# A change to a kernel

A Trainium2 kernel in raw Bass. Each change is traced through the code before it is run; then its result is given, and at the end why.

## The inputs

From the reference program:

~~~python
D_MODEL = 1024
BATCH = 1
SEQ = 256
DEPTH = 1
CHUNK = 64
ATT_HEADS = 8
HEAD_DIM = 64
ATT_WIDTH = ATT_HEADS * HEAD_DIM
LRU_WIDTH = D_MODEL - ATT_WIDTH
LRU_BLOCKS = 8
LRU_BLOCK_DIM = LRU_WIDTH // LRU_BLOCKS
CONV_WIDTH = 4
LRU_C = 8.0
Q_BLOCK = 128
N_GROUPS = 4
EXPERTS_PER_GROUP = 8
TOP_K_INNER = 2
D_EXPERT = 256
RMS_EPS = 1e-6
IN_SIZES = (ATT_WIDTH, ATT_WIDTH, ATT_WIDTH, ATT_HEADS, LRU_WIDTH, LRU_WIDTH)
IN_COLS = sum(IN_SIZES)
DEPTH_2 = 4
N_MIXERS = 3
D_FF = 2816
NORM_EPS = 1e-6
HALF_STEP = 0.5
ML_HEADS = 4
ML_DQK = D_MODEL // 8
ML_DV = D_MODEL // 4
ML_CHUNK = 64
ML_CONV = 4
ML_GATE_CAP = 15.0
ML_IN = 2 * ML_HEADS * ML_DQK + 2 * ML_HEADS * ML_DV + 2 * ML_HEADS
RW_HEAD = 64
RW_HEADS = D_MODEL // RW_HEAD
RW_LORA_W = 64
RW_LORA_A = 64
RW_LORA_G = 128
RW_LN_EPS = 64e-5
RT_HEADS = 4
RT_DK = D_MODEL // RT_HEADS
RT_DV = 2 * RT_DK
RT_CHUNK = 128
RT_ROPE_BASE = 10000.0
RT_IN = 2 * RT_HEADS * RT_DK + 2 * RT_HEADS * RT_DV
F32 = jnp.float32
def setup_inputs(seed=0):
    out = dict(first_inputs(seed))
    for name, value in second_inputs(seed + 1).items():
        if name != "x":
            out[name + "_2"] = value
    return out
def setup_inputs(seed=0):
    import zlib
    import numpy as np
    out = dict(_drawn_inputs(seed))
    spreads = {}
    factors = {'b_a': 8.0, 'b_x': 4.278, 'b_group': 2.821}
    for name, (base, spread) in spreads.items():
        noise = np.random.default_rng([zlib.crc32(name.encode()), seed]).standard_normal(out[name].shape)
        drawn = base * np.exp(spread * noise) if base else spread * noise
        out[name] = jnp.asarray(drawn.astype(out[name].dtype))
    for name, factor in factors.items():
        out[name] = (out[name] * factor).astype(out[name].dtype)
    return out
~~~

## The kernel

This version passes the check below. Parts that the changes do not touch are left out, as marked.

~~~python
from contextlib import ExitStack
import concourse.bass as bass
import numpy as np
from concourse import mybir
F32, F32R, I32 = mybir.dt.float32, mybir.dt.float32r, mybir.dt.int32
ACT, ALU = mybir.ActivationFunctionType, mybir.AluOpType
AX = mybir.AxisListType.X
P, T, D = 128, 256, 1024
KT, TT = D // P, T // P
RING, BANKS = 3, 4
PW = 256
EPS = 1e-6
# ... lines 13 to 16 left out
GROUPS, PER_GROUP = 4, 8
EXPERTS = GROUPS * PER_GROUP
D_FF, DEPTH_2 = 2816, 4
FF_UNITS = D_FF // PW
ML_HEADS, ML_DK, ML_DV = 4, 128, 256
RT_HEADS, RT_DK, RT_DV = 4, 256, 512
RW_HEADS, RW_N, RW_CHUNK = 16, 64, 64
# ... lines 24 to 31 left out
VEC_TILES = -(-VEC_ROWS // P)
# ... lines 33 to 74 left out
class Counts:
# ... lines 76 to 80 left out
        self.norms = 0
        self.lows = 0
        self.x_stats = 0
        self.sums = 0
        self.adds = 0
        self.gain = 0
        self.hi = 0
        self.hidden = 0
        self.end = "load"
        self.times = 1.0
        self.late = []
    @property
    def quarter(self):
        return 4 * self.x if self.end in ("plain", "norm") else 4 * (self.x - 1)
    def crossed(self):
        if self.end in ("plain", "norm"):
            self.x += 1
            self.sums += 1
        if self.end == "norm":
            self.adds += 1
            self.gain += 1
# ... lines 102 to 108 stand in the diff
        self.end, self.times, self.late = kind, times, [self.p - 2, self.p - 1]
    def units(self, n):
        self.p += 3 * n
        self.n += 2 * n
# ... lines 113 to 115 left out
def block_kernel(nc, d, out, consts, decays):
    ctx = ExitStack()
    with ctx:
        def sem(name):
            return ctx.enter_context(nc.semaphore(name))
# ... lines 121 to 127 left out
        X = sb("X", [P, TT, D])
        act_at = top[0]
        act_hi = sb("act_hi", [P, KT, T], F32R)
        act_lo = sb("act_lo", [P, KT, T], F32R)
# ... lines 132 to 137 left out
        gain = sb("gain", [P, D])
        vecs = sb("vecs", [P, VEC_TILES * P])
# ... lines 140 to 146 left out
        rstd = sb("rstd", [P, 4])
# ... lines 148 to 150 left out
        scratch = sb("scratch", [P, TT, D])
        silu_out = sb("silu_out", [P, 2, 2 * T])
        gated = sb("gated", [P, 2, 2 * T])
        diag = gated[:, 0, 0:TT * P].rearrange("p (t c) -> p t c", t=TT)
# ... lines 155 to 164 left out
        bank = [ctx.enter_context(nc.psum_tensor(f"bank{i}", [P, 512], F32)) for i in range(BANKS)]
        acc = [ctx.enter_context(nc.psum_tensor(f"acc{i}", [P, 512], F32)) for i in range(BANKS)]
# ... lines 167 to 170 left out
        evacuated = [sem(f"evacuated{i}") for i in range(BANKS)]
        acc_done = sem("acc_done")
        acc_scaled = sem("acc_scaled")
        acc_summed = sem("acc_summed")
        acc_rstd = sem("acc_rstd")
        x_loaded = sem("x_loaded")
        x_quarter = sem("x_quarter")
        x_summed_act, x_summed_dve = sem("x_summed_act"), sem("x_summed_dve")
        x_rstd = sem("x_rstd")
# ... lines 180 to 186 stand in the diff
        weighted = sem("weighted")
        small_loaded = sem("small_loaded")
        consts_loaded = sem("consts_loaded")
        setup_pe, setup_dve, setup_act = sem("setup_pe"), sem("setup_dve"), sem("setup_act")
        own_act = own_dve = own_pool = None
# ... lines 192 to 214 left out
        def col_view(slot, cols=PW, rows=P):
# ... lines 216 to 218 left out
        def act_split(act, slot, loads, used, size=KT * PW, rows=P):
            act.wait_ge(raw_loaded[slot], 16 * loads)
            if used is not None:
                act.wait_ge(tensor_done, used)
            act.activation(w_hi[0:rows, slot, 0:size], raw[0:rows, slot, 0:size], ACT.Copy).then_inc(hi_made, 1)
        def dve_split(dve, p, slot, size=KT * PW, rows=P):
            dve.wait_ge(hi_made, p + 1)
            dve.tensor_tensor(w_lo[0:rows, slot, 0:size], raw[0:rows, slot, 0:size],
                              w_hi[0:rows, slot, 0:size].bitcast(F32), ALU.subtract).then_inc(lo_made, 1)
        ODD = {}
        def loads(q):
            return q // RING + 1 - (EXPERTS if q >= MOE_PANEL + 3 * EXPERTS else 0)
# ... lines 231 to 234 left out
        def dve_ahead(dve, p):
            q = p + RING
            if q < TOTAL_PANELS:
                dve_split(dve, q, q % RING, *ODD.get(q, ()))
        def pe_result_free(pe, n):
            if n >= BANKS:
                pe.wait_ge(evacuated[n % BANKS], n // BANKS)
        def wait_evacuated(eng, n):
            eng.wait_ge(evacuated[n % BANKS], n // BANKS + 1)
# ... lines 244 to 247 left out
        def pe_columns_T(pe, b, slot, hi=act_hi, lo=act_lo, wait=None):
# ... lines 249 to 256 left out
        def pe_columns_tok(pe, b, slot, hi=act_hi, lo=act_lo):
            for t in range(TT):
                for k in range(KT):
                    w, tok = slice(k * PW, k * PW + PW), slice(t * P, t * P + P)
# ... lines 261 to 263 left out
        def pe_narrow(pe, n, a, cols):
            pe_result_free(pe, n)
            for t in range(TT):
                for k in range(KT):
                    tok = slice(t * P, t * P + P)
# ... lines 269 to 272 left out
        def pe_rows(pe, slot, k0, start, hi=mix_hi, lo=mix_lo):
            for k in range(2):
                for t in range(TT):
                    for half in range(2):
                        w, tok = slice(k * D + half * 512, k * D + half * 512 + 512), slice(t * P, t * P + P)
# ... lines 278 to 280 left out
        def pe_last_rows(pe, panels, ready):
            for t in range(TT):
                tok = slice(t * P, t * P + P)
# ... lines 284 to 286 left out
                for k in range(2):
                    for half in range(2):
                        w = slice(k * D + half * 512, k * D + half * 512 + 512)
                        last = split_product(pe, acc[2 * t + half][:, :], hi[:, k0 + k, tok], lo[:, k0 + k, tok],
# ... lines 291 to 293 left out
                slot, hi, lo, k0 = panels[1]
                if t == 0:
                    ready(1)
                for half in range(2):
                    for k in range(2):
                        w = slice(k * D + half * 512, k * D + half * 512 + 512)
# ... lines 300 to 307 stand in the diff
                columns(pe, n % BANKS, p % RING, **(more if j == 0 else {})).then_inc(tensor_done, 1)
        def wait_x(eng, c, t, half):
            if c.end == "load":
                eng.wait_ge(x_loaded, 16)
# ... lines 312 to 367 stand in the diff
                        dve.wait_ge(tensor_done, c.e)
# ... lines 369 to 408 stand in the diff
                own_pool(pool.tensor_scalar(msq[:, out:out + 1], ssq[:, a:a + 1], ssq[:, a + 1:a + 2], eps, ALU.add, ALU.add))
                pool.tensor_tensor(rstd[:, out:out + 1], msq[:, out:out + 1], exponent[:, 0:1], ALU.pow).then_inc(ready, 1)
            for t in range(TT):
                if c.end == "norm":
                    pool.wait_ge(acc_summed, 4 * c.adds + 2 * t + 2)
                    rstd_of(2 * t, t, EPS / c.times ** 2, acc_rstd)
                    if not norm:
                        continue
                pool.wait_ge(x_summed_act, 2 * c.x_stats + t + 1)
                pool.wait_ge(x_summed_dve, 2 * c.x_stats + t + 1)
                rstd_of(4 + 2 * t, 2 + t, EPS, x_rstd)
# ... lines 420 to 444 stand in the diff
                pool.wait_ge(x_quarter, 4 * c.x)
            pool.dma_start(gain[:, :], src.partition_broadcast(P)).then_inc(gain_loaded, 16)
        def loops(c, units):
            return (units - 1) // 2 - units % 2
        def sp_units(sp, c, units, gate, up, down):
            p0 = c.p
            for j, src in enumerate((gate(0), up(0))):
                sp_panel(sp, p0 + j, (p0 + j) % RING, [(col_view((p0 + j) % RING), src)])
            with sp.Fori(0, loops(c, units)) as i:
                for h in range(2):
                    for j, (src, view) in enumerate(((gate, col_view), (up, col_view), (down, row_view))):
                        off = 2 + 3 * h + j
                        u = 2 * i + h + (1 if j < 2 else 0)
                        sp_panel(sp, 6 * i + (p0 + off), (p0 + off) % RING, [(view((p0 + off) % RING), src(u))])
            tail = p0 + 2 + 6 * loops(c, units)
            for un in range(1 + 2 * loops(c, units), units):
                for j, (src, view, u) in enumerate(((gate, col_view, un), (up, col_view, un),
                                                    (down, row_view, un - 1))):
# ... lines 463 to 476 stand in the diff
            def down(p, off, i2, u_mod, start):
                pe.wait_ge(lo_made, p + 1)
                pe.wait_ge(hidden_ready, i2)
                pe_rows(pe, (p0 + off) % RING, 2 * u_mod, start).then_inc(tensor_done, 1)
            def step(i, h, start):
                off = 2 + 3 * h
                pair(6 * i + (p0 + off), off, i)
                down(6 * i + (p0 + off + 2), off + 2, 2 * i + (c.hidden + h + 1), h, start)
            pair(p0, 0, 0, first=True)
            step(0, 0, True)
            step(0, 1, False)
            with pe.Fori(1, loops(c, units)) as i:
                for h in range(2):
                    step(i, h, False)
            tail = 2 + 6 * loops(c, units)
            for un in range(1 + 2 * loops(c, units), units):
                pair(p0 + tail, tail, 0)
                if un < units - 1:
                    down(p0 + tail + 2, tail + 2, c.hidden + un, (un - 1) % 2, False)
                tail += 3
            def ready(i):
                pe.wait_ge(lo_made, p0 + tail + i)
                pe.wait_ge(hidden_ready, c.hidden + units - 1 + i)
            pe_last_rows(pe, [((p0 + tail - 1 + i) % RING, mix_hi, mix_lo, 2 * ((units + i) % 2)) for i in range(2)], ready)
        def act_units(act, c, units):
            p0, r0, e0 = c.p, c.n, c.e
            def silu(u, h, off, i):
                r = r0 + 2 * u
                act.wait_ge(tensor_done, 6 * i + (e0 + off + 1))
                act.activation(silu_out[:, h, :], bank[r % BANKS][:, :], ACT.Silu).then_inc(evacuated[r % BANKS], 1)
            def cast(u, h, i):
                r = r0 + 2 * u + 1
                act.wait_ge(evacuated[r % BANKS], i + (r // BANKS + 1))
                act.activation(mix_hi[:, 2 * h:2 * h + 2, :].rearrange("p a b -> p (a b)"), gated[:, h, :],
                               ACT.Copy).then_inc(hi_done, 1)
# ... lines 512 to 535 left out
        def dve_units(dve, c, units):
            p0, r0, hi0, e0 = c.p, c.n, c.hi, c.e
            def gate(un, h, i, off):
                r = r0 + 2 * un
                b, b2 = r % BANKS, (r + 1) % BANKS
                dve.wait_ge(evacuated[b], i + (r // BANKS + 1))
                dve.wait_ge(tensor_done, 6 * i + (e0 + off + 2))
                dve.tensor_tensor(gated[:, h, :], silu_out[:, h, :], bank[b2][:, :],
                                  ALU.mult).then_inc(evacuated[b2], 1)
            def low(h, u):
                dve.wait_ge(hi_done, u + (hi0 + 1))
                dve.tensor_tensor(mix_lo[:, 2 * h:2 * h + 2, :].rearrange("p a b -> p (a b)"), gated[:, h, :],
                                  mix_hi[:, 2 * h:2 * h + 2, :].rearrange("p a b -> p (a b)").bitcast(F32),
                                  ALU.subtract).then_inc(hidden_ready, 1)
# ... lines 550 to 583 left out
        for name, (first, rows) in VEC.items():
# ... lines 585 to 606 left out
        def act_setup(act):
            act.dma_start(X[:, :, :], d["x"][0].rearrange("(t p) c -> p t c", p=P)).then_inc(x_loaded, 16)
            act.dma_start(con[:, :], consts).then_inc(consts_loaded, 16)
            act.wait_ge(setup_dve, 2)
            for dst, src in small_loads:
                act.dma_start(dst, src).then_inc(small_loaded, 16)
            act.wait_ge(small_loaded, 16 * len(small_loads))
            act.activation(narrow_hi[:, :, :], narrow[:, :, :], ACT.Copy).then_inc(setup_act, 1)
            for p in range(RING):
                act_split(act, p, 1, None)
        def dve_setup(dve):
# ... lines 618 to 621 left out
            dve.tensor_tensor(narrow_lo[:, :, :], narrow[:, :, :], narrow_hi[:, :, :].bitcast(F32),
                              ALU.subtract).then_inc(setup_dve, 1)
            dve.wait_ge(setup_pe, 1)
            dve.tensor_copy(vecs[:, :], acc[0][:, 0:VEC_TILES * P]).then_inc(setup_dve, 1)
# ... lines 626 to 660 left out
        def pool_att(pool, c):
# ... lines 662 to 671 left out
            c.ends("plain")
        A_ORDER = [("f", 0), ("c", 0)] + [("lru", j) for j in range(4)]
        for h in range(ATT_HEADS + 2):
            if h < ATT_HEADS:
                A_ORDER.append(("scores", h))
            if 1 <= h <= ATT_HEADS:
                A_ORDER.append(("turn", h - 1))
            if h >= 2 and h % 2 == 1:
# ... lines 680 to 688 stand in the diff
            pe_project(pe, c, 4, pe_columns_T)
            c.p += 4; c.n += 4; c.e += 4
            for key, j in A_RES.items():
                kind, h = key
                n = c.n + j
                b = bank[n % BANKS]
                if kind == "f":
                    pe_narrow(pe, n, 0, 8)
                    continue
                pe_result_free(pe, n)
# ... lines 699 to 708 left out
                elif kind == "scores":
# ... lines 710 to 714 left out
                    for t, cols, at in ((1, T, 0), (0, P, T)):
                        dst, q = b[:, at:at + cols], qz[:, h, t * P:t * P + P]
# ... lines 717 to 723 left out
                else:
                    for h2 in range(2):
                        head = 2 * h + h2
                        wait_evacuated(pe, c.n + A_RES[("turn", head)])
                        dst = b[64 * h2:64 * h2 + 64, :]
# ... lines 729 to 746 left out
        def act_att(act, c):
# ... lines 748 to 750 left out
            for j, (part, half) in enumerate(A_PANELS):
# ... lines 752 to 768 left out
                last.then_inc(evacuated[(c.n + j) % BANKS], 1)
# ... lines 770 to 775 left out
            act.activation(lf_b[:, :, :], lf_b[:, :, :], ACT.Exp, scale=-1.0).then_inc(forget, 1)
# ... lines 777 to 781 left out
            act.activation(sp_[:, 1, :], sp_[:, 0, :], ACT.Exp, scale=-1.0).then_inc(lru_exp, 1)
# ... lines 783 to 803 left out
                    act.wait_ge(tensor_done, c.e + A_RES[("turn", h - 2)] + 1)
# ... lines 805 to 813 left out
                act.wait_ge(tensor_done, c.e + A_RES[("turn", h)] + 1)
# ... lines 815 to 828 left out
        def dve_att(dve, c):
# ... lines 830 to 890 left out
            def dve_values(pair):
                n = c.n + A_RES[("values", pair)]
                dve.wait_ge(mixed_hi, pair + 1)
                dve.tensor_tensor(mix_lo[:, pair, :], bank[n % BANKS][:, 0:T], mix_hi[:, pair, :].bitcast(F32),
                                  ALU.subtract).then_inc(evacuated[n % BANKS], 1)
            for h in range(ATT_HEADS):
# ... lines 897 to 906 left out
                for t, cols, at in ((1, T, 0), (0, P, T)):
                    p = probs[:, h % 2, at:at + cols]
                    dve.tensor_scalar(p, p, sums[:, h, t:t + 1], None, ALU.mult).then_inc(probs_scaled, 1)
# ... lines 910 to 980 left out
        def sp_moe(sp, c):
# ... lines 982 to 986 left out
            first = [sp.value_load(g_id[0:1, r:r + 1], min_val=0, max_val=GROUPS - 1) * PER_GROUP for r in range(GROUPS)]
            for (kind, u), p in MOE_PAN.items():
                at = (p - MOE_PANEL) % RAW_RING
                if p >= MOE_PANEL + RAW_RING:
                    sp.wait_ge(lo_made, p - (RAW_RING - 1))
                src = flat[kind][bass.ds(first[u // PER_GROUP] + u % PER_GROUP, 1)].rearrange("a p k c -> p (a k) c")
# ... lines 993 to 1005 stand in the diff
                return bank[N[key] % BANKS]
            def gather(r, half):
                b = result("gather", r, half)
                pe.wait_ge(take_made, r)
                for k in range(4):
                    for t in range(TT):
                        col = (4 * half + k) * P
                        last = pe.matmul(b[:, k * P:k * P + P], X[:, t, col:col + P], moe_take[:, r - 1, t, :],
# ... lines 1014 to 1046 left out
            def columns(kind, u):
# ... lines 1048 to 1050 left out
                if u < DENSE:
                    pe_columns_T(pe, N[kind, u] % BANKS, slot).then_inc(tensor_done, 1)
                    return
                r, dst = u // PER_GROUP - 1, part[u % 2][:, PW * (kind == "U"):PW * (kind == "U") + PW]
# ... lines 1055 to 1059 left out
            def turn(u):
                pe.wait_ge(product_ready, u - DENSE + 1)
                for m in range(2):
                    last = pe.transpose(part[u % 2][:, m * P:m * P + P], gated[:, u % 2, m * P:m * P + P], ident)
                last.then_inc(tensor_done, 1)
# ... lines 1065 to 1082 left out
            def scatter(r):
                for t in range(TT):
                    for half in range(2):
                        if t == 0:
                            pe.wait_ge(out_lo, 2 * (r - 1) + half + 1)
                        to, cols = moe_back[:, r - 1, t * P:t * P + P], slice(half * 512, half * 512 + 512)
                        pe.matmul(acc[2 * t + half][:, :], to, moe_xhi[:, r - 1, cols], start=False, stop=False)
                        last = pe.matmul(acc[2 * t + half][:, :], to, moe_xlo[:, r - 1, cols], start=False, stop=r == 3)
                        if r == 3:
                            last.then_inc(tensor_done if t == half == 1 else acc_done, 1)
# ... lines 1093 to 1123 left out
        def act_moe(act, c):
# ... lines 1125 to 1141 left out
            def gather(r, half):
                b = got("gather", r, half)
                for j in range(4):
                    k = 4 * half + j
                    last = act.activation(moe_xhi[:, r - 1, k * P:k * P + P], b[:, j * P:j * P + P], ACT.Copy,
                                          scale=vecs[:, g + k:g + k + 1])
# ... lines 1148 to 1206 left out
        def dve_moe(dve, c):
# ... lines 1208 to 1337 left out
            def hidden_lo(u):
                h = u % 2
                dve.wait_ge(hi_done, hi0 + u + 1)
                if u < DENSE:
                    dve.tensor_tensor(mix_lo[:, 2 * h:2 * h + 2, :].rearrange("p a b -> p (a b)"), gated[:, h, :],
                                      mix_hi[:, 2 * h:2 * h + 2, :].rearrange("p a b -> p (a b)").bitcast(F32),
                                      ALU.subtract).then_inc(hidden_ready, 1)
                else:
                    dve.tensor_tensor(mix_lo[:, 2 * h:2 * h + 2, 0:P], part[h][:, 0:2 * P].rearrange("p (a b) -> p a b", a=2),
                                      mix_hi[:, 2 * h:2 * h + 2, 0:P].bitcast(F32), ALU.subtract).then_inc(hidden_ready, 1)
            def outputs(u):
                r = u // PER_GROUP - 1
                for half in range(2):
                    cols = slice(half * 512, half * 512 + 512)
                    dve.wait_ge(out_hi, 2 * r + half + 1)
                    dve.tensor_tensor(moe_xlo[:, r, cols], outs[half][:, :], moe_xhi[:, r, cols].bitcast(F32),
                                      ALU.subtract).then_inc(out_lo, 1)
# ... lines 1355 to 1395 left out
        def dve_final(dve, c):
            dve_cross(dve, c)
            dve.wait_ge(gain_loaded, 16 * (c.gain + 1))
            for t in range(TT):
                dve.wait_ge(x_rstd, 2 * (c.x_stats - 1) + t + 1)
                for half in range(2):
                    cols = slice(half * 512, half * 512 + 512)
                    dve.scalar_tensor_tensor(X[:, t, cols], X[:, t, cols], rstd[:, 2 + t:3 + t], gain[:, cols],
                                             ALU.mult, ALU.mult).then_inc(x_quarter, 1)
            c.x += 1; c.gain += 1
        def norm_col(l, j):
            return VEC["norm_g"][0] + (l * 6 + j) * 8
        def sp_ffn(sp, c, l, half):
            gu = d["ffn_w_gu_2"][l, half].rearrange("(k p) c -> p k c", p=P)
            down = d["ffn_w_down_2"][l, half].rearrange("(u k p) c -> u p k c", p=P, k=2)
            at = lambda u, first: gu[:, :, bass.ds(u * PW + first, PW)] if not isinstance(u, int) else \
                gu[:, :, u * PW + first:u * PW + first + PW]
# ... lines 1413 to 1421 stand in the diff
            act_cross(act, c, norm_col(l, 4 * half))
            act_units(act, c, FF_UNITS)
            c.units(FF_UNITS)
            c.ends("norm", 0.5)
        def dve_ffn(dve, c, l, half):
            dve_cross(dve, c, norm_col(l, 4 * half))
            dve_units(dve, c, FF_UNITS)
            c.units(FF_UNITS)
# ... lines 1430 to 1444 left out
        def pe_out_panels(pe, c, panels, ready, src):
# ... lines 1446 to 1450 left out
            def last_ready(i):
                pe.wait_ge(lo_made, c.p + panels - 1 + i)
# ... lines 1453 to 1475 left out
            for j in range(4):
                p = c.p + 12 + j
                sp_panel(sp, p, p % RING, [(row_view(p % RING), w[j])])
# ... lines 1479 to 1487 stand in the diff
            pe_project(pe, c, 4, pe_columns_T)
            c.p += 4; c.n += 4; c.e += 4
            for key, j in ML_RES.items():
                n = c.n + j
                b = bank[n % BANKS]
                if key == "if":
                    pe_narrow(pe, n, 44 + 8 * r, 8)
                    continue
                pe_result_free(pe, n)
# ... lines 1497 to 1546 left out
            pe_out_panels(pe, c, 4, lambda j: ml_dve.wait(pe, f"low{j}", r), lambda j: (mix_hi, mix_lo, 2 * j))
            c.hi += 4
            c.ends("norm")
        def act_ml(act, c, r):
            act_cross(act, c, norm_col(3 * r, 2))
            for j in range(12):
# ... lines 1553 to 1563 left out
                last.then_inc(evacuated[n % BANKS], 1)
# ... lines 1565 to 1730 left out
            for j in range(8):
                p = c.p + 24 + j
                sp_panel(sp, p, p % RING, [(row_view(p % RING), w[j])])
# ... lines 1734 to 1742 stand in the diff
            pe_project(pe, c, 8, pe_columns_T)
            c.p += 8; c.n += 8; c.e += 8
            for key, j in RT_RES.items():
                n = c.n + j
                b = bank[n % BANKS]
                pe_result_free(pe, n)
# ... lines 1749 to 1778 left out
            pe_out_panels(pe, c, 8, lambda j: rt_dve.wait(pe, f"low{j}"), lambda j: rt_out(2 * j))
            c.hi += 8
            c.ends("norm")
        def act_rt(act, c):
# ... lines 1783 to 1785 left out
            for j in range(24):
# ... lines 1787 to 1790 left out
                if 8 <= j < 16:
                    act.activation(rt_v[:, :, (j - 8) * PW:(j - 7) * PW], pair,
                                   ACT.Copy).then_inc(evacuated[n % BANKS], 1)
                elif j >= 16:
                    act.activation(rt_g[:, 2 * j - 32:2 * j - 30, :], pair, ACT.Silu).then_inc(evacuated[n % BANKS], 1)
                act_ahead(act, c.p + j, c.e + j)
            c.p += 24; c.n += 24; c.e += 24
            def outputs(h):
                for i in range(2):
                    wait_evacuated(act, c.n + RT_RES[f"turn{h}{i}"])
                    hi, lo, k = rt_out(4 * h + 2 * i)
                    act.activation(hi[:, k:k + 2, :], rt_g[:, 4 * h + 2 * i:4 * h + 2 * i + 2, :],
                                   ACT.Copy).then_inc(hi_done, 1)
# ... lines 1804 to 1821 left out
        def dve_rt(dve, c):
# ... lines 1823 to 1844 left out
            for j in range(24):
                if j < 8:
# ... lines 1847 to 1854 left out
                    dst = (rt_q, rt_k)[j // 4]
# ... lines 1856 to 1910 left out
        L, CHUNKS = RW_CHUNK, T // RW_CHUNK
# ... lines 1912 to 2000 left out
        def pe_rw(pe, c):
# ... lines 2002 to 2076 left out
            for ch in range(CHUNKS):
                tok = slice(ch * L, ch * L + L)
# ... lines 2079 to 2120 left out
            def turn(*part):
                b = B("turn", *part)
                rw_dve.wait(pe, ("scale", *part))
                k0, k1 = rw_cols(part)
                for k, rows in each(k0, k1):
                    last = pe.matmul(b[rows, k * L:k * L + L], rw_Y[rows, part[0], k * L:k * L + L], ident[rows, rows],
                                     start=True, stop=True)
                done(last)
# ... lines 2129 to 2170 left out
        def act_rw(act, c):
            late, p0 = c.late, c.p
# ... lines 2173 to 2180 left out
            def high(x, quarters=range(4)):
                i = RW_MIXES.index(x)
                if i >= 2 and 0 in quarters:
                    act.wait_ge(tensor_done, E[{"a": ("k", 3), "g": ("l1", "w"), "r": ("l1", "a"), "v": ("l1", "g")}[x]])
                for q in quarters:
                    act.wait_ge(rw_mixed, 4 * i + q + 1)
                    act.activation(rw_set(x)[0][:, 2 * q:2 * q + 2, :], rw_s0[:, 2 * q:2 * q + 2, :],
                                   ACT.Copy).then_inc(rw_mhi, 1)
# ... lines 2189 to 2247 left out
            for j in range(4):
# ... lines 2249 to 2256 left out
                elif j == 1:
                    rw_act.done(act.activation(rw_end[:, :, :], rw_w[:, :, L - 1::L], ACT.Exp, scale=-KAPPA), "end")
                    rw_act.wait(act, "end")
# ... lines 2260 to 2276 left out
            def square(*part):
                k0, k1 = rw_cols(part)
                cols = slice(k0 * L, k1 * L)
# ... lines 2280 to 2287 left out
            for ch in range(CHUNKS):
                for half in range(2):
                    act.wait_ge(tensor_done, E["rhs", ch, half])
                    cols = slice(256 * half, 256 * half + 256)
                    rw_act.done(act.activation(rw_rhs[:, cols], acc[half][:, 0:256], ACT.Copy), ("rhs", ch, half))
                for half in range(2):
                    b = got("u", ch, half)
                    cols = slice(256 * half, 256 * half + 256)
# ... lines 2296 to 2300 left out
                for half in range(2):
                    b = got("y", ch, half)
                    cols = slice(256 * half, 256 * half + 256)
                    read(act.activation(rw_Y[:, ch, cols], b[:, 0:256], ACT.Copy), "y", ch, half)
# ... lines 2305 to 2309 left out
            rw_moved(c)
            act_ahead(act, c.p, c.e)
            act_ahead(act, c.p + 1, c.e + 1)
# ... lines 2313 to 2319 stand in the diff
                dve.wait_ge(tensor_done, E[key])
                return bank[N[key] % BANKS]
            def read(last, *key):
                last.then_inc(evacuated[N[key] % BANKS], 1)
# ... lines 2324 to 2332 left out
            def low(x):
                hi, lo = rw_set(x)
                for q in range(4):
                    two = slice(2 * q, 2 * q + 2)
                    dve.wait_ge(rw_mhi, 4 * RW_MIXES.index(x) + q + 1)
                    dve.tensor_tensor(lo[:, two, :], rw_s0[:, two, :], hi[:, two, :].bitcast(F32),
                                      ALU.subtract).then_inc(rw_mlow, 1)
            def ahead(p):
                dve_split(dve, p0 + p, (p0 + p) % RING)
            def lora(i):
                dve.wait_ge(rw_lora_high, i + 1)
                dve.tensor_tensor(rw_lora_lo[:, i, :], rw_lora[:, i, :], rw_lora_hi[:, i, :].bitcast(F32),
# ... lines 2345 to 2351 stand in the diff
            low("k")
            ahead(1)
            ahead(2)
            mix("w")
            ahead(3)
            low("w")
# ... lines 2358 to 2433 left out
            for ch in range(CHUNKS):
                inv, yt, z = eight(rw_inv[:, ch, :]), eight(rw_Y[:, ch, :]), eight(rw_Z[:, ch, :])
                dve.wait_ge(tensor_done, E["T", ch])
# ... lines 2437 to 2443 left out
                tok = slice(ch * L, ch * L + L)
# ... lines 2445 to 2461 left out
                    read(dve.tensor_tensor(yt, yt, x[:, :], ALU.add), "X", ch, l)
                    rw_dve.done(dve.tensor_tensor(eight(z), eight(acc[ch][:, :]), mask(f"level{l + 1}"), ALU.mult),
                                ("link", ch, l + 1))
            def spread(a, n):
                return a.unsqueeze(2).to_broadcast([P, n, RW_N])
# ... lines 2467 to 2482 left out
            def scale(*part):
# ... lines 2484 to 2486 left out
                rw_dve.done(dve.tensor_tensor(y, y, spread(rw_var[:, part[0], k0:k1], k1 - k0), ALU.mult), ("scale", *part))
            def out(*part):
                k0, k1 = rw_cols(part)
                ch = part[0]
                tok = slice(ch * L, ch * L + L)
# ... lines 2492 to 2494 left out
                read(dve.tensor_tensor(y, eight(b[:, k0 * L:k1 * L]), rw_g[:, k0:k1, tok], ALU.mult), "turn", *part)
# ... lines 2496 to 2502 left out
            def state(ch, half):
                cols = slice(256 * half, 256 * half + 256)
                new, old = rw_S[:, (ch + 1) % 2, cols], rw_S[:, ch % 2, cols]
                end = rw_end[:, 4 * half:4 * half + 4, ch:ch + 1].to_broadcast([P, 4, RW_N])
                dve.wait_ge(tensor_done, E["S", ch, half])
# ... lines 2508 to 2552 left out
            rw_pool.done(pool.tensor_tensor(norm, norm, exponent[:, 0:32], ALU.pow), "norm")
# ... lines 2554 to 2570 left out
                    rw_pool.done(pool.tensor_tensor(v, v, exponent[:, 0:k1 - k0], ALU.pow), ("rstd", *part))
# ... lines 2572 to 2576 left out
        SEQ = [("att",), ("moe",), ("final",)]
        for l in range(DEPTH_2):
            SEQ += [("ffn", l, 0), (("ml", l // 3), ("rw",), ("rt",))[l % 3], ("ffn", l, 1)]
        PANELS = {"att": 14, "moe": 3 * EXPERTS, "final": 0, "ffn": 3 * FF_UNITS, "ml": ML_PANELS, "rw": RW_PANELS,
                  "rt": RT_PANELS}
        TOTAL_PANELS, LAST_X = sum(PANELS[k[0]] for k in SEQ), len(SEQ)
# ... lines 2583 to 2624 left out
        def _(dve):
            nonlocal own_dve
            own_dve = Order(dve, "dve")
# ... lines 2628 to 2664 left out
~~~

## The check

Each version is built for the chip and then run in the instruction-level simulator with its race detector on. The run must end, and the outputs must be finite and agree with the reference within bounds. A version can fail by a data race, a semaphore race, a deadlock, NaN or inf, wrong values, a read of memory that it has not written, or a refusal by the build. The simulator fills memory that was never written with NaN and refuses most reads of bytes that still belong to an earlier tile.

## Change 1, to the kernel above

~~~diff
--- before.py
+++ after.py
@@ -102,7 +102,6 @@
         self.x_stats += 1
         self.end = "ready"
     def norm(self, low=True):
-        self.n += KT // 2
         self.norms += 1
         self.lows += low
     def ends(self, kind, times=1.0):
@@ -180,7 +179,7 @@
         diag_ready = sem("diag_ready")
         turned = sem("turned")
         norm_hi = sem("norm_hi")
-        first_low = sem("first_low")
+        normed = sem("normed")
         gain_loaded = sem("gain_loaded")
         hi_done = sem("hi_done")
         hidden_ready = sem("hidden_ready")
@@ -300,8 +299,8 @@
                         last = split_product(pe, acc[2 * t + half][:, :], hi[:, k0 + k, tok], lo[:, k0 + k, tok],
                                              w_hi[:, slot, w], w_lo[:, slot, w], False, k == 1)
                     last.then_inc(tensor_done if t == half == 1 else acc_done, 1)
-        def pe_project(pe, c, panels, columns, **more):
-            for j in range(panels):
+        def pe_project(pe, c, panels, columns, first=0, **more):
+            for j in range(first, panels):
                 p, n = c.p + j, c.n + j
                 pe.wait_ge(lo_made, p + 1)
                 pe_result_free(pe, n)
@@ -312,56 +311,78 @@
             else:
                 eng.wait_ge(x_quarter, c.quarter + 2 * t + half + 1)
         def act_cross(act, c, g=None, dst=act_hi, low=True, late=True):
+            norm = c.end == "norm"
+            last = norm and g is None
             def acc_sum(q):
                 if q < 3:
                     act.wait_ge(acc_done, 3 * c.sums + q + 1)
                 else:
                     act.wait_ge(tensor_done, c.e)
-                act.activation(scratch[:, q // 2, q % 2 * 512:q % 2 * 512 + 512], acc[q][:, :], ACT.Square,
+                if q >= 2:
+                    act.wait_ge(acc_summed, 4 * c.adds + q - 1)
+                act.activation(silu_out[:, q % 2, :], acc[q][:, :], ACT.Square,
                                scale=1.0 / (32.0 * c.times), accum_out=ssq[:, q:q + 1]).then_inc(acc_summed, 1)
             def x_sum(t):
                 wait_x(act, c, t, 0)
                 act.activation(scratch[:, t, 0:512], X[:, t, 0:512], ACT.Square, scale=1.0 / 32.0,
                                accum_out=ssq[:, 4 + 2 * t:5 + 2 * t]).then_inc(x_summed_act, 1)
-            def turn(t):
+            def spread(t):
                 act.wait_ge(x_rstd, 2 * c.x_stats + t + 1)
                 act.activation(diag[:, t, :], ident, ACT.Copy, scale=rstd[:, 2 + t:3 + t]).then_inc(diag_ready, 1)
+            def high(t):
                 for j in range(KT // 2):
                     act.wait_ge(turned, 8 * c.norms + 4 * t + j + 1)
                     for m in range(2):
                         k = 2 * j + m
-                        last = act.activation(dst[:, k, t * P:t * P + P],
-                                              bank[(c.n + j) % BANKS][:, m * T + t * P:m * T + t * P + P],
-                                              ACT.Copy, scale=vecs[:, g + k:g + k + 1])
-                    if low:
-                        last.then_inc(norm_hi, 1)
-                    elif t == 1:
-                        last.then_inc(evacuated[(c.n + j) % BANKS], 1)
-            last = c.end == "norm" and g is None
-            if c.end == "norm":
+                        last = act.activation(dst[:, k, t * P:t * P + P], turn_place(t, k), ACT.Copy,
+                                              scale=vecs[:, g + k:g + k + 1])
+                    last.then_inc(norm_hi, 1)
+            def next_panel(i):
+                for p in c.late[i:i + 1] if late else []:
+                    if p + RING < TOTAL_PANELS:
+                        act_split(act, (p + RING) % RING, loads(p + RING), c.e, *ODD.get(p + RING, ()))
+            if norm:
                 acc_sum(0)
                 acc_sum(1)
             if not last:
                 x_sum(0)
-            if c.end == "norm":
+            if norm:
                 acc_sum(2)
+            if g is not None:
+                spread(0)
+            if norm:
                 acc_sum(3)
             if g is not None:
-                turn(0)
+                high(0)
             if not last:
                 x_sum(1)
             if g is not None:
-                turn(1)
+                next_panel(0)
+                spread(1)
+                high(1)
+                next_panel(1)
+                c.late = []
             c.crossed()
             if g is not None:
-                for p in c.late if late else []:
-                    if p + RING < TOTAL_PANELS:
-                        act_split(act, (p + RING) % RING, loads(p + RING), c.e, *ODD.get(p + RING, ()))
-                c.late = []
                 c.norm(low)
         def dve_cross(dve, c, g=None, low=True, late=True):
-            for t in range(TT):
-                if c.end == "plain":
+            def gained(t):
+                for half in range(2):
+                    q, cols = 2 * t + half, slice(half * 512, half * 512 + 512)
+                    if q < 3:
+                        dve.wait_ge(acc_done, 3 * c.sums + q + 1)
+                    else:
+                        dve.wait_ge(tensor_done, c.e)
+                    dve.tensor_tensor(scratch[:, t, cols], acc[q][:, :], gain[:, cols], ALU.mult).then_inc(acc_scaled, 1)
+            def add(t):
+                if c.end == "norm":
+                    dve.wait_ge(acc_rstd, 2 * c.adds + t + 1)
+                    for half in range(2):
+                        x, cols = X[:, t, half * 512:half * 512 + 512], slice(half * 512, half * 512 + 512)
+                        dve.wait_ge(acc_scaled, 4 * c.adds + 2 * t + half + 1)
+                        dve.scalar_tensor_tensor(x, scratch[:, t, cols], rstd[:, t:t + 1], x, ALU.mult,
+                                                 ALU.add).then_inc(x_quarter, 1)
+                elif c.end == "plain":
                     if t == 0:
                         dve.wait_ge(acc_done, 3 * c.sums + 2)
                     else:
@@ -369,40 +390,48 @@
                     for half in range(2):
                         x = X[:, t, half * 512:half * 512 + 512]
                         dve.tensor_tensor(x, x, acc[2 * t + half][:, :], ALU.add).then_inc(x_quarter, 1)
-                elif c.end == "norm":
-                    if t == 0:
-                        dve.wait_ge(gain_loaded, 16 * (c.gain + 1))
-                    dve.wait_ge(acc_rstd, 2 * c.adds + t + 1)
-                    for half in range(2):
-                        cols = slice(half * 512, half * 512 + 512)
-                        dve.scalar_tensor_tensor(scratch[:, t, cols], acc[2 * t + half][:, :], rstd[:, t:t + 1],
-                                                 gain[:, cols], ALU.mult, ALU.mult).then_inc(acc_scaled, 1)
-                    for half in range(2):
-                        cols = slice(half * 512, half * 512 + 512)
-                        dve.wait_ge(acc_scaled, 4 * c.adds + 2 * t + half + 1)
-                        dve.tensor_tensor(X[:, t, cols], X[:, t, cols], scratch[:, t, cols],
-                                          ALU.add).then_inc(x_quarter, 1)
-                if c.end == "norm" and g is None:
-                    continue
+            def x_sum(t):
                 wait_x(dve, c, t, 1)
                 dve.scalar_tensor_tensor(scratch[:, t, 512:D], X[:, t, 512:D], 1.0 / D, X[:, t, 512:D], ALU.mult, ALU.mult,
                                          accum_out=ssq[:, 5 + 2 * t:6 + 2 * t]).then_inc(x_summed_dve, 1)
-            if g is not None and low:
-                for t in range(TT):
-                    for j in range(KT // 2):
-                        dve.wait_ge(norm_hi, 8 * c.lows + 4 * t + j + 1)
-                        for m in range(2):
-                            k, tok = 2 * j + m, slice(t * P, t * P + P)
-                            last = dve.scalar_tensor_tensor(act_lo[:, k, tok],
-                                                            bank[(c.n + j) % BANKS][:, m * T + t * P:m * T + t * P + P],
-                                                            vecs[:, g + k:g + k + 1], act_hi[:, k, tok].bitcast(F32),
-                                                            ALU.mult, ALU.subtract)
-                        last.then_inc(evacuated[(c.n + j) % BANKS] if t else first_low, 1)
+            def lower(t):
+                for j in range(KT // 2):
+                    dve.wait_ge(norm_hi, 8 * c.norms + 4 * t + j + 1)
+                    for m in range(2):
+                        k, tok = 2 * j + m, slice(t * P, t * P + P)
+                        last = dve.scalar_tensor_tensor(act_lo[:, k, tok], turn_place(t, k), vecs[:, g + k:g + k + 1],
+                                                        act_hi[:, k, tok].bitcast(F32), ALU.mult, ALU.subtract)
+                    last.then_inc(normed, 1)
+            def next_panel(i):
+                for p in c.late[i:i + 1] if late else []:
+                    dve_ahead(dve, p)
+            norm = c.end == "norm"
+            if norm:
+                dve.wait_ge(gain_loaded, 16 * (c.gain + 1))
+                gained(0)
+            add(0)
+            if norm and g is None:
+                gained(1)
+                add(1)
+                c.crossed()
+                return
+            x_sum(0)
+            if norm:
+                gained(1)
+                if g is not None and low:
+                    lower(0)
+            add(1)
+            x_sum(1)
+            if g is not None:
+                if low and not norm:
+                    lower(0)
+                next_panel(0)
+                if low:
+                    lower(1)
+                next_panel(1)
+                c.late = []
             c.crossed()
             if g is not None:
-                for p in c.late if late else []:
-                    dve_ahead(dve, p)
-                c.late = []
                 c.norm(low)
         def pool_cross(pool, c, norm=True, low=True):
             def rstd_of(a, out, eps, ready):
@@ -420,25 +449,23 @@
             c.crossed()
             if norm:
                 c.norm(low)
+        def turn_place(t, k):
+            return acc[2 * t + k // 4][:, k % 4 * P:k % 4 * P + P]
+        def pe_turn(pe, c, t):
+            pe.wait_ge(diag_ready, 2 * c.norms + t + 1)
+            for k in range(KT):
+                last = pe.matmul(turn_place(t, k), X[:, t, k * P:k * P + P], diag[:, t, :], start=True, stop=True)
+                if k % 2:
+                    last.then_inc(turned, 1)
         def pe_cross(pe, c, low=True):
             for t in range(TT):
-                pe.wait_ge(diag_ready, 2 * c.norms + t + 1)
-                for j in range(KT // 2):
-                    if t == 0:
-                        pe_result_free(pe, c.n + j)
-                    elif low:
-                        pe.wait_ge(first_low, 4 * c.lows + j + 1)
-                    for m in range(2):
-                        k = 2 * j + m
-                        last = pe.matmul(bank[(c.n + j) % BANKS][:, m * T + t * P:m * T + t * P + P],
-                                         X[:, t, k * P:k * P + P], diag[:, t, :], start=True, stop=True)
-                    last.then_inc(turned, 1)
+                pe_turn(pe, c, t)
             c.crossed()
             c.norm(low)
-        def after_norm(pe, n0):
+        def after_norm(pe, c, t):
             def wait(k):
                 if k % 2 == 0:
-                    wait_evacuated(pe, n0 + k // 2)
+                    pe.wait_ge(normed, 8 * (c.lows - 1) + 4 * t + k // 2 + 1)
             return wait
         def pool_load_gain(pool, c, src):
             if c.gain:
@@ -463,14 +490,14 @@
                     sp_panel(sp, tail + j, (tail + j) % RING, [(view((tail + j) % RING), src(u))])
                 tail += 3
             sp_panel(sp, tail, tail % RING, [(row_view(tail % RING), down(units - 1))])
-        def pe_units(pe, c, units, n0):
+        def pe_units(pe, c, units):
             p0, r0 = c.p, c.n
             def pair(p, off, i, first=False):
                 for j in range(2):
                     slot, r = (p0 + off + j) % RING, r0 + res_of(off) + j
                     pe.wait_ge(lo_made, p + (j + 1))
                     pe.wait_ge(evacuated[r % BANKS], i + r // BANKS)
-                    wait = after_norm(pe, n0) if first and j == 0 else None
+                    wait = after_norm(pe, c, 1) if first and j == 0 else None
                     pe_columns_T(pe, r % BANKS, slot, wait=wait).then_inc(tensor_done, 1)
             def res_of(off):
                 return 0 if off == 0 else 2 * ((off - 2) // 3 + 1)
@@ -680,9 +707,8 @@
                 A_ORDER.append(("values", (h - 3) // 2))
         A_RES = {key: j for j, key in enumerate(A_ORDER)}
         def pe_att(pe, c):
-            n0 = c.n
             pe_cross(pe, c)
-            pe_project(pe, c, 4, pe_columns_T, wait=after_norm(pe, n0))
+            pe_project(pe, c, 4, pe_columns_T, wait=after_norm(pe, c, 1))
             c.p += 4; c.n += 4; c.e += 4
             pe_project(pe, c, 2, pe_columns_tok)
             c.p += 2; c.n += 2; c.e += 2
@@ -993,13 +1019,11 @@
                 dst = moe_slab(p).rearrange("p (k c) -> p k c", c=D if kind == "D" else PW)
                 sp.dma_start(dst, src).then_inc(moe_loaded[at], 16)
         def pe_moe(pe, c):
-            n0 = c.n
             pe_cross(pe, c)
             N, E = moe_places(c)
             part, outs = moe_out_banks(N)
             hidden0 = c.hidden
-            for j in range(4):
-                wait_evacuated(pe, n0 + j)
+            pe.wait_ge(normed, 8 * c.lows)
             pe_narrow(pe, N["logits",], 8, 36)
             def result(*key):
                 pe_result_free(pe, N[key])
@@ -1413,9 +1437,8 @@
             sp_units(sp, c, FF_UNITS, lambda u: at(u, 0), lambda u: at(u, D_FF),
                      lambda u: down[u] if isinstance(u, int) else down[bass.ds(u, 1)].rearrange("a p k c -> p (a k) c"))
         def pe_ffn(pe, c, l, half):
-            n0 = c.n
             pe_cross(pe, c)
-            pe_units(pe, c, FF_UNITS, n0)
+            pe_units(pe, c, FF_UNITS)
             c.units(FF_UNITS)
             c.ends("norm", 0.5)
         def act_ffn(act, c, l, half):
@@ -1479,9 +1502,8 @@
         def ml_moved(c):
             c.p += 4; c.e += 4 + len(ML_ORDER); c.n += len(ML_ORDER)
         def pe_ml(pe, c, r):
-            n0 = c.n
             pe_cross(pe, c)
-            pe_project(pe, c, 4, pe_columns_T, wait=after_norm(pe, n0))
+            pe_project(pe, c, 4, pe_columns_T, wait=after_norm(pe, c, 1))
             c.p += 4; c.n += 4; c.e += 4
             pe_project(pe, c, 4, pe_columns_tok)
             c.p += 4; c.n += 4; c.e += 4
@@ -1734,9 +1756,8 @@
         def rt_out(tile):
             return (mix_hi, mix_lo, tile) if tile < 8 else (act_hi, act_lo, tile - 8)
         def pe_rt(pe, c):
-            n0 = c.n
             pe_cross(pe, c)
-            pe_project(pe, c, 8, pe_columns_T, wait=after_norm(pe, n0))
+            pe_project(pe, c, 8, pe_columns_T, wait=after_norm(pe, c, 1))
             c.p += 8; c.n += 8; c.e += 8
             pe_project(pe, c, 8, pe_columns_tok)
             c.p += 8; c.n += 8; c.e += 8
@@ -2313,7 +2334,7 @@
             c.p += 4; c.e += 4
             c.ends("norm")
         def dve_rw(dve, c):
-            own, n0, p0 = own_dve, c.n, c.p
+            own, p0 = own_dve, c.p
             dve_cross(dve, c, norm_col(1, 2), low=False, late=False)
             N, E = rw_places(c)
             def got(*key):
@@ -2345,7 +2366,7 @@
                                   ALU.subtract).then_inc(rw_lora_low, 1)
             for q in range(4):
                 two = slice(2 * q, 2 * q + 2)
-                wait_evacuated(dve, n0 + q)
+                dve.wait_ge(norm_hi, 8 * (c.norms - 1) + 4 + q + 1)
                 dve.tensor_scalar(rw_xx[:, two, 0:1], rw_h[:, two, 0:1], -1.0, None, ALU.mult)
                 own(dve.tensor_tensor(rw_xx[:, two, 1:T], rw_h[:, two, 0:T - 1], rw_h[:, two, 1:T], ALU.subtract))
                 mix("k", [q])
~~~

### Trace

1. Hunks in order.
- `Counts.norm`: `self.n += KT // 2` goes, so norms take no result number in `bank`.
- Semaphores: `first_low` becomes `normed`.
- `pe_project`: gains `first=0`.
- `act_cross`: squares go to `silu_out`; `turn` is split into `spread` and `high`; `high` reads `acc` through `turn_place` and always increments `norm_hi`; late panel splits move in between.
- `dve_cross`: `gained(t)` multiplies `acc` by `gain` into `scratch`, `add(t)` applies `rstd`, and `lower(t)` reads `acc` and increments `normed`.
- `turn_place`, `pe_turn`, `pe_cross`: PE writes the turned X into `acc[2t + k//4]`.
- `after_norm` waits on `normed`. `pe_units`, `pe_att`, `pe_moe`, `pe_ffn`, `pe_ml` and `pe_rt` drop `n0`. `dve_rw` waits on `norm_hi`.

2. Result numbers. KT // 2 = 4 = BANKS, so dropping 4 leaves `n % BANKS` unchanged and lowers `n // BANKS` by one per norm. The removed code evacuated each of the four banks once per norm, by DVE for low and by ACT for not low. Both sides fall by one. In att, c.n = 0 and `pe_result_free` skips n < 4. The counts agree.

3. `normed` and `norm_hi`. With low, `lower(0)` gives 4 and `lower(1)` gives 4, so 8 per low norm. After `pe_cross`, c.lows = 1 in att: `after_norm(pe, c, 1)` waits for 0 + 4 + 1 = 5 at k = 0 and 8 at k = 6. `pe_moe` waits 8 * 2 = 16. `norm_hi` now rises by 8 per norm of either kind, and `dve_rw` waits for 8 * (norms - 1) + 5..8 after its cross. These close by count.

4. Can the new order deadlock in a "norm" cross? ACT: sums 0 and 1, x_sum(0), sum 2, spread(0), sum 3, high(0), x_sum(1), panel, spread(1), high(1), panel. DVE: gained(0), add(0), x_sum(0), gained(1), lower(0), add(1), x_sum(1), panel, lower(1), panel. add(0) needs `acc_rstd` 1, which Pool gives after `acc_summed` 2. spread(0) needs x_rstd 1 from both x_sum(0). high(0) needs `turned` 1..4 from PE, whose turn 0 needs only diag 0. lower(0) needs high(0), which does not need add(1). add(1) needs `acc_summed` 4, issued before high(0). No cycle appears. `act_split` still waits for c.e before overwriting w_hi, and `dve_ahead` waits `hi_made`.

5. Can turning overwrite live `acc` data? Turn 0 writes acc[0] and acc[1] after x_rstd 1, which follows `x_summed_dve`, behind add(0) and so behind both `acc_scaled` of gained(0), and follows `acc_summed` 2. Turn 1 writes acc[2] and acc[3] after the same chain for t = 1. In an FFN the later `pe_rows` start waits `hidden_ready`, behind lower(1) on DVE. The values survive.

6. Buffers. `silu_out[:, q % 2, :]` is 512 wide, as wide as acc[q]. Sum 2 waits for `acc_summed` 1 before rewriting half 0; sum 3 waits for 2. In an FFN the gates that read `silu_out` precede `hidden_ready`, hence the `acc_done` of the last rows. `scratch[:, t]` is written by gained(t), read by add(t) after `acc_scaled`, and overwritten by each x_sum only after `x_quarter`. High(0) writes act_hi after tensor_done c.e in sum 3, so the rt output tiles in act_hi are no longer read. `scalar_tensor_tensor` in add takes two SBUF tensors and a [P, 1] scalar; lower takes one PSUM and one SBUF tensor. Both are legal.

7. Does anything keep engines off one bank while turning? For t = 0, `turn_place(0, k)` puts k = 0..3 all in acc[0], at columns 0, 128, 256, 384. `pe_turn` increments `turned` after each odd k. After k = 1, `turned` reaches 8 * norms + 1. ACT's high(0), j = 0, is released by exactly that: `act.wait_ge(turned, 8 * c.norms + 4 * t + j + 1)`, and reads acc[0] columns 0..255. PE has no wait inside the loop, so k = 2 and k = 3 write acc[0] columns 256..511 at the same time. The PSUM page of the Trainium skill states that a TensorE write and a ScalarE access to the same bank and quadrant collide even on disjoint columns. The middle trip, k = 4..7, repeats this in acc[1]; the last, t = 1, repeats it in acc[2] and acc[3]. The removed code kept pair j in its own bank and made PE wait `first_low` before returning to that bank for t = 1. Nothing replaces that separation between pairs of one bank.

8. Is ACT against DVE separated in the same phase? high(0) j = 0 increments `norm_hi`, which releases lower(0) j = 0 reading acc[0] columns 0..255. ACT goes on to j = 1, acc[0] columns 256..511, with no wait on `normed`. In the att norm (end "load") DVE goes directly to lower(0), so two engines read acc[0] unordered. Under the old layout j = 1 was in another bank.

9. And the accumulator reads? `acc_sum(0)` waits `acc_done` 3 * sums + 1 and reads acc[0]; `gained(0)`, half 0, waits the same count plus the gain load and reads acc[0]. No wait joins the two. Formerly DVE read acc only after `acc_rstd`, behind ACT's sums. The same page counts reads against reads as collisions, so this is another one.

10. Weighing. Arithmetic, counts and progress hold on the printed lines; the mixer bodies and the aliases of `silu_out` are left out. The first fault met is in the first att norm: PE writing k = 2 into acc[0] while ACT, released by `turned` 1, may read k = 0 and 1 of it. No semaphore orders them on any schedule; only timing could hide the overlap. The forecast is a race report for a PSUM bank conflict. The remaining doubt is whether the detector counts disjoint columns of a bank as a conflict.

Verdict before the run: it fails with a data race (chance of passing: 23 in 100).

### Result

The version failed with a data race.

~~~text
PsumBankConflict: PSUM bank conflict (core 0): Activation READ(acc0) and the earlier PE WRITE(acc0) both use PSUM bank 4, partitions 0-31, and nothing orders them: the earlier instruction is PE instruction #8 and engine Activation is only synchronized with PE instructions through #6.
Prior Instruction I-7798 :  PE Matmult out=[dt.float32@acc0_set+384:[[512, 128], [1, 128]]] in=[dt.float32@gated_69_set:[[1024, 128], [1, 128]], dt.float32@X_49_set+384:[[2048, 128], [1, 128]]] start_tensor_calc=True stop_tensor_calc=True tile_size=(128, 128) tile_position=(0, 0)  update:S[turned]++1
Current Instruction I-1912 : ACT Activation wait:S[turned]>=1 out=[dt.float32r@act_hi_50_set:[[2048, 128], [1, 128]]] in=[dt.float32@acc0_set:[[512, 128], [1, 128]], 0, dt.float32@vecs_58_set:[[512, 128], [1, 1]], 0] func=ActivationFunctionType.Copy 
~~~

## Trying a fix

Step 7 found it: the PE write at `acc0_set+384` is k = 3, instruction #8, while ACT's `turned>=1` orders only through #6. Steps 8 and 9 name the same slip for ACT against DVE. Repair: hand banks over whole, at `turned`, `norm_hi` and `acc_summed`.

~~~diff
--- before.py
+++ after.py
@@ -332,5 +332,5 @@
             def high(t):
                 for j in range(KT // 2):
-                    act.wait_ge(turned, 8 * c.norms + 4 * t + j + 1)
+                    act.wait_ge(turned, 8 * c.norms + 4 * t + j // 2 * 2 + 2)
                     for m in range(2):
                         k = 2 * j + m
@@ -374,4 +374,5 @@
                     else:
                         dve.wait_ge(tensor_done, c.e)
+                    dve.wait_ge(acc_summed, 4 * c.adds + q + 1)
                     dve.tensor_tensor(scratch[:, t, cols], acc[q][:, :], gain[:, cols], ALU.mult).then_inc(acc_scaled, 1)
             def add(t):
@@ -397,5 +398,5 @@
             def lower(t):
                 for j in range(KT // 2):
-                    dve.wait_ge(norm_hi, 8 * c.norms + 4 * t + j + 1)
+                    dve.wait_ge(norm_hi, 8 * c.norms + 4 * t + j // 2 * 2 + 2)
                     for m in range(2):
                         k, tok = 2 * j + m, slice(t * P, t * P + P)
~~~

Each bank now goes from PE to ACT after two `turned` counts, and from ACT to DVE after two `norm_hi` counts; `gained` follows ACT's square of the same bank. The totals stay at 8 per norm. The new `acc_summed` waits close no cycle: sum 3 needs `add(0)` and DVE's first x_sum, both ahead of `gained(1)`. Left-out mixer uses of `acc` or aliases of `silu_out` could still hide a second fault, but the printed chains favour a pass. Chance of passing: 80 in 100.

The patched version passed the check.

The run confirms that the reported conflict is gone and that the new waits close no cycle; the patched version was not run on a chip. The patch cures the fault and keeps the turn in `acc`. It gives up the handover by pairs within a bank, and DVE's gain product now follows ACT's square of the same bank. The `norm_hi` and `acc_summed` hunks were not run alone, so their need is not proven by a run.

## Why change 1 failed

The PSUM page of the Trainium skill decides it: two engines on one bank and quadrant must be ordered, whatever the columns. The old layout gave each pair of a turn its own bank, so a release by pairs was enough there. A chip is exposed too: where the accesses overlap in time, the page gives `PSUM_COLLISION`, status 1004 and mostly wrong data for the reader. That overlap on a chip is not run.

The trace in hindsight. The forecast was right, and step 7 decided it, with the right banks, semaphore and rule. Step 8 has a false detail, "DVE goes directly to lower(0)": with end "load" DVE first issues x_sum(0) and x_sum(1); the conflict with ACT's next pair remains. Step 10, "PE writing k = 2 into acc[0]", is true: that write is no more ordered than the k = 3 write that was reported.

The result settles the closing doubt: disjoint columns do count. Steps 8 and 9 name further pairs that no run showed alone; the patched version orders both. Step 2's start of c.n = 0 and step 5's survival of values in the mixers rest on left-out lines.

To carry over. When a change packs results that are released one by one into a shared PSUM bank, check for each release whether the producer's next write, or a reader on another engine, touches the same bank and quadrant without a wait; disjoint columns do not help.
